# Two-layer attention network with FFN, token mixing and memory cross-attention

A Trainium2 kernel in Tile, and a series of changes to it. Each change is traced through the code, then its result is given.

The kernel keeps activations feature-major, as eight blocks of 128 features by 512 tokens, and splits the operands of the projections and logits into a high and a low float32r part, so that `mm3` sums three products in PSUM. `proj` streams weights through the three-slot pool `wp` and accumulates over up to 22 row blocks into one PSUM bank, which the vector engine then evacuates. Attention goes from `logits` in `sc` through `softmax` in SBUF and PE transposes in `pt` to `pvmul` in `pv`. `wout` adds the output projection to the residual block by block and calls `nxt`, which splits the new block, sums its squares and may store it. Tile places the semaphores, and pool slots limit how far the engines run ahead of each other.

## The inputs

The reference program's inputs, by name, type and shape:

~~~text
x: float32 [1, 512, 1024]
norm_g: float32 [2, 1024]
w_in: float32 [2, 1024, 4040]
mla_qa_g: float32 [2, 256]
mla_w_uq: float32 [2, 256, 384]
mla_kva_g: float32 [2, 128]
mla_w_ukv: float32 [2, 128, 512]
diff_lambda: float32 [2, 4, 32]
diff_subln_g: float32 [2, 64]
conv_w: float32 [2, 3, 256]
w_out: float32 [2, 1024, 1024]
rel_bias: float32 [32, 12]
final_g: float32 [1024]
mem_2: float32 [1, 256, 1024]
g_ffn1_2: float32 [1, 1024]
w_ffn1_gu_2: float32 [1, 1024, 5632]
w_ffn1_down_2: float32 [1, 2816, 1024]
g_mix_2: float32 [1, 1024]
w_in_2: float32 [1, 1024, 3072]
rel_bias_2: float32 [32, 16]
g_out_a_2: float32 [1, 768]
g_out_b_2: float32 [1, 256]
w_out_2: float32 [1, 1024, 1024]
g_cross_2: float32 [1, 1024]
g_mem_2: float32 [1, 1024]
w_cq_2: float32 [1, 1024, 1024]
w_ckv_2: float32 [1, 1024, 2048]
w_co_2: float32 [1, 1024, 1024]
g_ffn2_2: float32 [1, 1024]
w_ffn2_gu_2: float32 [1, 1024, 5632]
w_ffn2_down_2: float32 [1, 2816, 1024]
g_final_2: float32 [1024]
~~~

## The kernel

This version passes the check below. Parts that the changes do not touch are left out, as marked.

~~~python
import math
from contextlib import ExitStack
import numpy as np
import concourse.bass as bass
import concourse.tile as tile
from concourse import mybir
F32 = mybir.dt.float32
F32R = mybir.dt.float32r
I32 = mybir.dt.int32
AF = mybir.ActivationFunctionType
OP = mybir.AluOpType
AX = mybir.AxisListType
PSUM = bass.MemoryType.PSUM
DRAM = bass.MemoryType.DRAM
P = 128
S = 512
D = 1024
KT = 8
DEPTH = 2
DFF = 2816
FT = DFF // P
NMEM = 256
EPS = 1e-6
NEG = -1e30
WCH = 1024
UPITCH = 640
UCOPY = 37
_GC = {}
_n = 0
for _k, _w in (("norm0", 8), ("norm1", 8), ("qa0", 2), ("qa1", 2), ("kva0", 1), ("kva1", 1), ("sub0", 1), ("sub1", 1),
               ("conv0", 6), ("conv1", 6), ("final", 8), ("ffn1", 8), ("mix", 8), ("outa", 6), ("outb", 2),
               ("cross", 8), ("mem", 8), ("ffn2", 8), ("final2", 8)):
    _GC[_k] = (_n, _w)
    _n += _w
NG = _n
NPART = 6
YORDER = (2, 3, 0, 1, 6, 7, 4, 5)
class Net:
    def __init__(self, tc, es, A, out):
        self.tc, self.nc, self.A, self.out = tc, tc.nc, A, out
        nc = self.nc
        pool = lambda **k: es.enter_context(tc.tile_pool(**k))
        self.cst = pool(name="cst", bufs=1)
        self.xhl = pool(name="xhl", bufs=8)
        self.wp = pool(name="wp", bufs=3)
        self.wr = pool(name="wr", bufs=2)
        self.ev = pool(name="ev", bufs=3)
        self.sm = pool(name="sm", bufs=4)
        self.pj = pool(name="pj", bufs=3, space=PSUM)
        self.sc = pool(name="sc", bufs=2, space=PSUM)
        self.pt = pool(name="pt", bufs=2, space=PSUM)
        self.pv = pool(name="pv", bufs=1, space=PSUM)
        self.dr = pool(name="dr", bufs=1, space=DRAM)
        self.nw, self.wmod = 0, 0
        self.banks = []
        self.ident = self.cst.tile([P, P], F32, name="ident")
        self.gain = self.cst.tile([P, NG], F32, name="gain")
        self.ones = self.cst.tile([P, 2], F32, name="ones")
        nc.sync.dma_start(self.gain, A["gain"])
        nc.sync.dma_start(self.ident, A["ident"])
        nc.vector.memset(self.ones, 1.0)
    def g(self, name, i=0):
        c = _GC[name][0] + i
        return self.gain[:, c:c + 1]
    def urgent(self, offset=2500):
        return self.tc.high_priority(offset=offset)
    def wload(self, src, pool=None, tag="w"):
        nc = self.nc
        n = src.shape[1]
        with self.urgent(6000):
            raw = self.wr.tile([P, WCH], F32, name="raw", tag="raw")
            w = WCH if pool is None else n
            h = (pool or self.wp).tile([P, w], F32R, name="wh", tag=tag + "h")
            l = (pool or self.wp).tile([P, w], F32R, name="wl", tag=tag + "l")
            nc.sync.dma_start(raw[:, :n], src)
            nc.scalar.activation(h[:, :n], raw[:, :n], AF.Copy)
            self.nw += 1
            eng = nc.vector if self.wmod and self.nw % self.wmod == 0 else nc.gpsimd
            eng.tensor_tensor(l[:, :n], raw[:, :n], h[:, :n], op=OP.subtract)
        return h, l
    def mm3(self, ps, a, b, start, stop):
        nc = self.nc
        nc.tensor.matmul(ps, a[0], b[0], start=start, stop=False)
        nc.tensor.matmul(ps, a[0], b[1], start=False, stop=False)
        nc.tensor.matmul(ps, a[1], b[0], start=False, stop=stop)
    def pbank(self):
        p = self.banks.pop(0) if self.banks else "pj"
        return getattr(self, p).tile([P, S], F32, name=p, tag=p)
    def proj(self, src, xs, n=S):
        ps = self.pbank()
        kts = len(xs)
        w = None
        for k in range(kts):
            if k % 8 == 0:
                w = self.wload(src[:, k * P:min(kts, k + 8) * P])
            c = slice((k % 8) * P, (k % 8 + 1) * P)
            self.mm3(ps[:, :n], (w[0][:, c], w[1][:, c]), (xs[k][0][:, :n], xs[k][1][:, :n]), k == 0, k == kts - 1)
        return ps
    def proj_tok(self, srcs, xs, width, evac, toks=4):
        ws = [self.wload(s) for s in srcs]
        kc = srcs[0].shape[1] // width
        for t in range(toks):
            ps = self.pbank()
            tt = slice(t * P, (t + 1) * P)
            for k in range(len(xs)):
                w = ws[k // kc]
                c = slice((k % kc) * width, (k % kc + 1) * width)
                self.mm3(ps[:, :width], (xs[k][0][:, tt], xs[k][1][:, tt]), (w[0][:, c], w[1][:, c]),
                         k == 0, k == len(xs) - 1)
            evac(t, ps)
    def rstd(self, w, n):
        nc = self.nc
        y = self.sm.tile([P, 16], F32, name="rsy", tag="rsy")
        t = self.sm.tile([P, 16], F32, name="rst", tag="rst")
# ... lines 115 to 123 left out
    def sums(self, ps, c0, tiles, toks=4):
        for t in range(toks):
            for i, q in enumerate(tiles):
                self.nc.tensor.matmul(ps[:, c0 + t:c0 + t + 1], q[:, t * P:(t + 1) * P], self.ones[:, 0:1],
                                      start=i == 0, stop=i == len(tiles) - 1)
    def meaneps(self, ps, n, dim):
        v = self.sm.tile([P, 16], F32, name="rsv", tag="rsv")
        self.nc.vector.tensor_scalar(v[:, :n], ps, 0.5 / dim, 0.5 * EPS, op0=OP.mult, op1=OP.add)
        return v
    def bank(self, pj=False):
        if pj:
            return self.pj.tile([P, S], F32, name="pj", tag="pj")
        return self.pv.tile([P, S], F32, name="pv", tag="pv")
    def bcast(self, r, c0, toks=4, pj=False):
        ps = self.bank(pj)
        for t in range(toks):
            self.nc.tensor.transpose(ps[:, t * P:(t + 1) * P], r[:, c0 + t:c0 + t + 1].to_broadcast([P, P]), self.ident)
        return ps
    def rows(self, r, c0=0, toks=4, pool=None):
        ps = self.bcast(r, c0, toks)
        R = (pool or self.ev).tile([P, S], F32, name="R", tag="R", bufs=1)
        self.nc.scalar.activation(R[:, :toks * P], ps[:, :toks * P], AF.Copy)
        return R
    def square(self, acc, src, first, dve, scale=None, n=S):
        nc = self.nc
        kw = {} if scale is None else dict(scale=scale)
        if first:
            nc.scalar.activation(acc[:, :n], src, AF.Square, **kw)
        else:
            q = self.ev.tile([P, S], F32, name="sq", tag="sq", bufs=1)
            nc.scalar.activation(q[:, :n], src, AF.Square, **kw)
            eng = nc.vector if dve else nc.gpsimd
            eng.tensor_tensor(acc[:, :n], acc[:, :n], q[:, :n], op=OP.add)
    def acc(self, name="acc"):
        return self.ev.tile([P, S], F32, name=name, tag=name, bufs=1)
    def norm(self, acc, dim=D, toks=4, pj=False):
        ps = self.bank(pj)
        self.sums(ps, 0, acc if isinstance(acc, list) else [acc], toks)
        v = self.meaneps(ps[:, :toks], toks, dim)
        return self.rstd(v[:, :toks], toks)
    def xsplit(self, src, gcol, n=S, eng=None, cst=None):
        nc = self.nc
        h = self.xhl.tile([P, S], F32R, name="xh", tag="xh")
        l = self.xhl.tile([P, S], F32R, name="xl", tag="xl")
        sc = gcol if cst is None else cst
        nc.scalar.activation(h[:, :n], src, AF.Copy, scale=sc)
        nc.vector.scalar_tensor_tensor(l[:, :n], src, sc, h[:, :n], op0=OP.mult, op1=OP.subtract)
        return h, l
    def hl(self, h, l, src, sub=None):
        nc = self.nc
        nc.scalar.activation(h, src, AF.Copy)
        (sub or nc.gpsimd).tensor_tensor(l, src, h, op=OP.subtract)
    def evt(self, tag="ev", bufs=3, pool=None):
        return (pool or self.ev).tile([P, S], F32, name=tag, tag=tag, bufs=bufs)
    def evac_hl(self, ps, R, h, l, scale=None):
        nc = self.nc
        t = self.evt()
        n = h.shape[1]
        if scale is None:
            nc.vector.tensor_tensor(t[:, :n], ps[:, :n], R[:, :n], op=OP.mult)
        else:
            nc.vector.scalar_tensor_tensor(t[:, :n], ps[:, :n], scale, R[:, :n], op0=OP.mult, op1=OP.mult)
        self.hl(h, l, t[:, :n])
    def xload(self, src, pool=None):
        t = self.evt() if pool is None else self.evt("xo", 2, pool)
        self.nc.sync.dma_start(t, src)
        return t
    def attn_pools(self, es, qk, v, npt):
        tc = self.tc
        pool = lambda **k: es.enter_context(tc.tile_pool(reuse_waits="tile", **k))
# ... lines 194 to 199 left out
        for half, n in enumerate(npt):
            ts = []
            for i in range(n):
                hl = [self.ap.tile([P, 2 + 2 * half, 256], F32R, name=f"pt{c}{half}{i}") for c in "hl"]
                for t in hl:
                    self.nc.vector.memset(t[:, 1 + 2 * half, 0:P].bitcast(F32), 0.0)
                ts.append(hl)
            self.pts.append(ts)
        self.npt = 0
    def next_pt(self):
        self.npt += 1
        return [ts[self.npt % len(ts)] for ts in self.pts]
    def strip(self, dram, h, mask):
        nc = self.nc
        t = self.tp.tile([P, S], F32, name="strip", tag="strip")
        a = dram[:]
        nc.sync.dma_start(t, bass.AP(tensor=a.tensor, offset=a.offset + h * UCOPY * UPITCH + 127,
                                     ap=[[UPITCH - 32, 4], [UPITCH - 1, 32], [1, S]]))
        if mask:
            nc.gpsimd.memset(t[0:64, 448:512], NEG)
        return t
    def logits(self, q, k, r0, nr, qt):
        kn = P * (qt + 1)
        n = max(256, kn)
        ps = self.sc.tile([P, S], F32, name="sc", tag="sc")
        rr = slice(r0, r0 + nr)
        qq = slice(qt * P, (qt + 1) * P)
        self.mm3(ps[:, :n], (q[0][rr, qq], q[1][rr, qq]), (k[0][rr, :n], k[1][rr, :n]), True, True)
        return ps, kn
    def softmax(self, ps, kn, bias):
        nc = self.nc
        st = self.st.tile([P, S], F32, name="st", tag="st")
        nm = self.sm.tile([P, 2], F32, name="nm", tag="nm", bufs=8)
        nc.vector.tensor_tensor_reduce(st[:, :kn], ps[:, :kn], bias, -1.0, 3e38, OP.add, OP.min, nm[:, 0:1])
        nc.scalar.activation(st[:, :kn], st[:, :kn], AF.Exp, bias=nm[:, 0:1], scale=-1.0, accum_out=nm[:, 1:2])
        return st, nm
    def recip(self, nm):
        r = self.sm.tile([P, 1], F32, name="rl", tag="rl", bufs=8)
        self.nc.vector.reciprocal(r, nm[:, 1:2])
        return r
    def transp(self, st, qt, pt):
        nc = self.nc
        ps = self.pt.tile([P, S], F32, name="pt", tag="pt")
        kn = P * (qt + 1)
        for k in range(qt + 1):
            nc.tensor.transpose(ps[:, k * P:(k + 1) * P], st[:, k * P:(k + 1) * P], self.ident)
        v = ps[:, :kn].rearrange("p (a b) -> p a b", b=P)
        h, l = (t[:, 0:qt + 1, P * (qt % 2):P * (qt % 2 + 1)] for t in pt[qt // 2])
        nc.scalar.activation(h, v, AF.Copy)
        nc.vector.tensor_tensor(l, v, h, op=OP.subtract)
    def pvmul(self, pt, V, h):
        nc = self.nc
        ps = self.pv.tile([P, S], F32, name="pv", tag="pv")
        for half in range(2):
            n = 2 + 2 * half
            for k in range(n):
                w = V[:, k, h].rearrange("p a d -> p (a d)")
                for i in range(2):
                    nc.tensor.matmul(ps[:, 256 * half:256 * half + 256], w, pt[half][i][:, k],
                                     start=k == 0 and i == 0, stop=k == n - 1 and i == 1)
        return ps
    def pvout(self, ps, o, half, gate=False):
        nc = self.nc
        rr = slice(64 * half, 64 * half + 64)
        t = self.evt("po", 2, self.ap)
        nc.scalar.activation(t[rr], ps[64:P], AF.Copy)
        if gate:
            nc.vector.tensor_tensor(t[rr], ps[0:64], t[rr], op=OP.add)
            nc.gpsimd.tensor_tensor(o[rr], o[rr], t[rr], op=OP.mult)
        else:
            nc.vector.tensor_tensor(o[rr], ps[0:64], t[rr], op=OP.add)
    def head(self, q, k, r0, nr, bias, V, h, o, half, gate=False):
        nc = self.nc
        pt = self.next_pt()
        for qt in range(4):
            ps, kn = self.logits(q, k, r0, nr, qt)
            st, nm = self.softmax(ps, kn, bias(qt))
            r = self.recip(nm)
            nc.vector.tensor_scalar(st[:, :kn], st[:, :kn], r, None, op0=OP.mult)
            self.transp(st, qt, pt)
        ps = self.pvmul(pt, V, h)
        self.pvout(ps, o, half, gate)
    def vsplit(self, V, t, ps, heads, rcol=None, width=64):
        nc = self.nc
        v = ps[:, :heads * 64].rearrange("p (a d) -> p a d", a=heads)
        with self.urgent():
            if rcol is None:
                nc.scalar.activation(V[:, t, :, 0, :], v, AF.Copy)
                nc.vector.tensor_tensor(V[:, t, :, 1, :], v, V[:, t, :, 0, :], op=OP.subtract)
            else:
                nc.scalar.activation(V[:, t, :, 0, :], v, AF.Copy, scale=rcol)
                nc.vector.scalar_tensor_tensor(V[:, t, :, 1, :], v, rcol, V[:, t, :, 0, :], op0=OP.mult, op1=OP.subtract)
    def vtile(self):
        return self.vp.tile([P, 4, 4, 2, 64], F32R, name="V", tag="V")
    def qkt(self, name="qk"):
        t = self.qkp.tile([P, 2, S], F32R, name=name, tag="qk")
        return t[:, 0, :], t[:, 1, :]
    def qkproj(self, src, xs, R, scale=None):
        ps = self.proj(src, xs)
        h, l = self.qkt()
        with self.urgent():
            self.evac_hl(ps, R, h, l, scale)
        return h, l
    def bias_table(self, rel, oneh, add, heads, name):
        nc = self.nc
        rb = self.sm.tile([32, 16], F32, name="rb", tag="rb", bufs=1)
        nc.sync.dma_start(rb[:, :heads], rel)
        d0 = self.dr.tile([heads, UPITCH], F32, name=name + "u")
# ... lines 308 to 320 left out
        d1 = self.dr.tile([heads, UCOPY, UPITCH], F32, name=name)
# ... lines 322 to 324 left out
    def gate(self, src, xs, R, G):
        nc = self.nc
        ps = self.proj(src, xs)
        with self.urgent():
            nc.vector.tensor_tensor(G, ps, R, op=OP.mult)
            th = self.evt("gv", 2)
            nc.scalar.activation(th, G, AF.Tanh, scale=0.5)
            nc.vector.scalar_tensor_tensor(G, th, 1.0, G, op0=OP.add, op1=OP.mult)
    def layer(self, l, xs, acc, xold, nxt):
        with ExitStack() as es:
            return self._layer(es, l, xs, acc, xold, nxt)
    def _layer(self, es, l, xs, acc, xold, nxt):
        nc, A, tc = self.nc, self.A, self.tc
        self.attn_pools(es, 10, 2, (2, 1))
        self.gp = es.enter_context(tc.tile_pool(name="gp", bufs=8, reuse_waits="tile"))
        ap, evt = self.ap, self.evt
        W = A["w_in"][l]
        lam0 = 0.8 - 0.6 * math.exp(-0.3 * l)
        self.banks = ["pj", "pj", "pj", "sc", "sc", "pt", "pt"]
        r = self.norm(acc)
        R = self.rows(r)
        zmask = ap.tile([P, S], F32, name="zmask")
        nc.gpsimd.memset(zmask, 0.0)
        nc.gpsimd.memset(zmask[0:64, 448:512], NEG)
        rope = ap.tile([P, S], F32, name="rope")
        nc.sync.dma_start(rope, A["rope"])
        tabc = lambda t: (lambda qt: t[:, 384 - P * qt:512])
        gtile = lambda: self.gp.tile([P, S], F32, name="G", tag="G")
# ... lines 353 to 356 left out
        self.proj_tok([A["w_bv"][l, i] for i in range(2)], xs, 256,
                      lambda t, ps: self.vsplit(Vb, t, ps, 4, r[:, t:t + 1]))
        qb, kb = [], []
        for j in range(2):
            qb.append(self.qkproj(W[3 + 2 * j], xs, R, 32 ** -0.5))
            kb.append(self.qkproj(W[4 + 2 * j], xs, R))
        lp = ap.tile([P, 4, 32], F32, name="lp")
        nc.sync.dma_start(lp, A["lam"][l:l + 1].to_broadcast([P, 4, 32]))
        lt = ap.tile([P, 2, 32], F32, name="lt")
        nc.vector.tensor_tensor(lt, lp[:, 0::2], lp[:, 1::2], op=OP.mult)
        ls = ap.tile([P, 4], F32, name="ls")
        nc.vector.tensor_reduce(ls[:, 0:2], lt, axis=AX.X, op=OP.add)
        nc.scalar.activation(ls[:, 0:2], ls[:, 0:2], AF.Exp)
        nc.vector.tensor_tensor(ls[:, 2:3], ls[:, 1:2], ls[:, 0:1], op=OP.subtract)
        nc.vector.tensor_scalar(ls[:, 2:3], ls[:, 2:3], -lam0, None, op0=OP.add)
        nlam = ls[:, 2:3]
        oB = [self.gp.tile([P, S], F32, name="o", tag="o", bufs=2) for _ in range(2)]
        for h in range(4):
            T = [tabc(self.strip(self.tab1, 2 * h + m, True)) for m in range(2)]
            pt = self.next_pt()
            for qt in range(4):
                e = []
                for m in range(2):
                    ps, kn = self.logits(qb[h // 2], kb[h // 2], 32 * (2 * (h % 2) + m), 32, qt)
                    e.append(self.softmax(ps, kn, T[m](qt)))
                r0, r1 = self.recip(e[0][1]), self.recip(e[1][1])
                nc.vector.tensor_tensor(r1, r1, nlam, op=OP.mult)
                s0, s1 = e[0][0][:, :kn], e[1][0][:, :kn]
                nc.gpsimd.tensor_scalar(s0, s0, r0, 1.0, op0=OP.mult, op1=OP.mult)
                nc.vector.scalar_tensor_tensor(s0, s1, r1, s0, op0=OP.mult, op1=OP.add)
                self.transp(e[0][0], qt, pt)
            self.pvout(self.pvmul(pt, Vb, h), oB[h // 2], h % 2)
        qi = [self.qkproj(W[m], xs, R) for m in range(2)]
        ps = self.proj(W[2], xs)
        ki = self.qkp.tile([P, 2, S], F32R, name="ki", tag="qk")
        kr = gtile()
        wi = ap.tile([P, 4, 8], F32, name="wi")
        with self.urgent():
            t = evt()
            nc.vector.tensor_tensor(t, ps, R, op=OP.mult)
            nc.scalar.activation(ki[0:32, 0], t[0:32], AF.Copy)
            nc.vector.tensor_tensor(ki[0:32, 1], t[0:32], ki[0:32, 0], op=OP.subtract)
            for gq in range(1, 4):
                nc.gpsimd.dma_start(ki[32 * gq:32 * gq + 32], ki[0:32])
            pw = self.bank(True)
            for q in range(4):
                nc.tensor.transpose(pw[:, 8 * q:8 * q + 8], t[32:40, q * P:(q + 1) * P], self.ident[32:40, 32:40])
            nc.vector.tensor_scalar(wi[:].rearrange("p a b -> p (a b)"), pw[:, 0:32], 1.0 / 16, None, op0=OP.mult)
            u = evt()
            nc.vector.tensor_tensor(kr[64:96], t[64:96], rope[64:96], op=OP.mult)
            nc.vector.tensor_tensor(u[64:96], t[96:P], rope[96:P], op=OP.mult)
            nc.vector.tensor_tensor(kr[64:96], kr[64:96], u[64:96], op=OP.add)
        sel = [None] + [ap.tile([P, P * (qt + 1)], F32, name=f"sel{qt}") for qt in (1, 2, 3)]
        m8 = ap.tile([P, 8], F32, name="m8")
        kk = qkpair(ki)
        for qt in (1, 2, 3):
            a = sel[qt]
            for h in range(8):
                ps, kn = self.logits(qi[h // 4], kk, 32 * (h % 4), 32, qt)
                s = self.st.tile([P, S], F32, name="st", tag="st")
                nc.scalar.activation(s[:, :kn], ps[:, :kn], AF.Relu)
                nc.vector.scalar_tensor_tensor(a, s[:, :kn], wi[:, qt, h:h + 1],
                                               zmask[:, 384 - P * qt:512] if h == 0 else a, op0=OP.mult, op1=OP.add)
        cq = [gtile() for j in range(3)]
        sq = [evt() for j in range(3)]
        for j in range(3):
            ps = self.proj(W[7 + j], xs)
            with self.urgent():
                nc.vector.tensor_tensor(cq[j], ps, R, op=OP.mult)
                nc.scalar.activation(sq[j], cq[j], AF.Square)
        with self.urgent(1000):
            ps = self.bank(True)
            self.sums(ps, 0, sq[0:2])
            self.sums(ps, 4, sq[2:3])
            v = self.sm.tile([P, 16], F32, name="rsv", tag="rsv")
            nc.vector.tensor_scalar(v[:, 0:4], ps[:, 0:4], 0.5 / 256, 0.5 * EPS, op0=OP.mult, op1=OP.add)
            nc.vector.tensor_scalar(v[:, 4:8], ps[:, 4:8], 0.5 / 128, 0.5 * EPS, op0=OP.mult, op1=OP.add)
            rl = self.rstd(v[:, :8], 8)
        G = [None] * 8
        def gates(ms):
            for m in ms:
                G[m] = gtile()
                self.gate(W[14 + m], xs, R, G[m])
        gates((2, 3))
        cn = []
        for j in range(3):
            if j != 1:
                Rl = self.bcast(rl, 4 * (j // 2), pj=True)
            gcol = self.g(f"qa{l}", j) if j < 2 else self.g(f"kva{l}")
            nc.vector.scalar_tensor_tensor(cq[j], cq[j], gcol, Rl, op0=OP.mult, op1=OP.mult)
            h, lo = self.qkt()
            self.hl(h, lo, cq[j])
            cn.append((h, lo))
        gates((0, 1))
        ps = self.pv.tile([P, S], F32, name="pv", tag="pv")
        for j in range(2):
            q = evt("po", 2, self.ap)
            nc.scalar.activation(q, oB[j], AF.Square)
            for t in range(4):
                nc.tensor.matmul(ps[:, 8 * j + 2 * t:8 * j + 2 * t + 2], q[:, t * P:(t + 1) * P], self.half2, start=True, stop=True)
        v = self.meaneps(ps[:, 0:16], 16, 64)
        rs = self.rstd(v[:, :16], 16)
        for j in range(2):
# ... lines 460 to 462 left out
            ps = self.pv.tile([P, S], F32, name="pv", tag="pv")
# ... lines 464 to 468 left out
        kA = [self.qkp.tile([P, 2, S], F32R, name="kA", tag="qk") for i in range(4)]
# ... lines 470 to 472 left out
        for i in range(2):
            psk = self.pj.tile([P, S], F32, name="pj", tag="pj")
# ... lines 475 to 482 left out
        for t in range(4):
            ps = self.pj.tile([P, S], F32, name="pj", tag="pj")
# ... lines 485 to 489 left out
        for h in range(4):
            ps = self.pj.tile([P, S], F32, name="pj", tag="pj")
# ... lines 492 to 518 left out
        for h in range(4):
            T = self.strip(self.tab1, 8 + h, True)
            def bias(qt):
                s = T[:, 384 - P * qt:512]
                if qt == 0:
                    return s
                b = self.st.tile([P, S], F32, name="bs", tag="bs", bufs=1)
                nc.gpsimd.tensor_tensor(b[:, :P * (qt + 1)], s, sel[qt], op=OP.add)
                return b[:, :P * (qt + 1)]
            self.head(qc[h // 2], kc[h // 2], 64 * (h % 2), 64, bias, Vc, h, G[4 + h // 2], h % 2, True)
        for j in range(2):
            y = gtile()
            psc = self.proj(W[20 + 4 * j], xs)
            with self.urgent():
                nc.vector.tensor_tensor(y, psc, R, op=OP.mult)
            psh = self.proj(W[21 + 4 * j], xs)
            u = ap.tile([P, S + 2], F32, name="cu", tag="cu", bufs=1)
            with self.urgent():
                nc.vector.tensor_tensor(y, psh, y, op=OP.mult)
                nc.gpsimd.memset(u[:, 0:2], 0.0)
                nc.gpsimd.tensor_tensor(u[:, 2:], y, R, op=OP.mult)
            nc.gpsimd.tensor_scalar(y, u[:, 0:S], self.g(f"conv{l}", j), 1.0, op0=OP.mult, op1=OP.mult)
            for w in (1, 2):
                nc.vector.scalar_tensor_tensor(y, u[:, w:w + S], self.g(f"conv{l}", 2 * w + j), y, op0=OP.mult, op1=OP.add)
            nc.gpsimd.tensor_tensor(y, y, R, op=OP.mult)
            psb = self.proj(W[22 + 4 * j], xs)
            with self.urgent():
                nc.vector.tensor_tensor(y, psb, y, op=OP.mult)
            gd = evt()
            self.gate(W[23 + 4 * j], xs, R, gd)
            nc.gpsimd.tensor_tensor(y, y, gd, op=OP.mult)
            G[6 + j] = y
        ys = [self.xsplit(G[m], None, cst=0.5 * (1.0 - lam0) if m in (2, 3) else 0.5) for m in YORDER[:6]]
        self.wout(A["w_out"][l], A["w_outb"][l], ys,
                  lambda: [self.xsplit(G[m], None, cst=0.5) for m in YORDER[6:]], xold, nxt, gtile)
    def wout(self, w, wb, ys, rest, xold, nxt, tile):
        nc = self.nc
        xn = []
        for m in range(NPART):
            xo = self.xload(xold[m])
            xn.append(tile())
            ps = self.proj(w[m, :, 0:6 * P], ys)
            with self.urgent():
                nc.vector.tensor_tensor(xn[m], xo, ps, op=OP.add)
        ys = ys + rest()
        m = 0
        for n in range(NPART, 8):
            xo = self.xload(xold[n])
            xn.append(tile())
            ps = self.proj(w[n], ys)
            with self.urgent():
                nc.vector.tensor_tensor(xn[n], xo, ps, op=OP.add)
                nxt(n, xn[n])
            while m * (8 - NPART) < (n + 1 - NPART) * NPART:
                if m % 4 == 0:
                    ws = self.wload(wb[:, m * 256:min(NPART, m + 4) * 256])
                ps = self.pbank()
                for k in range(2):
                    c = slice((m % 4 * 2 + k) * P, (m % 4 * 2 + k + 1) * P)
                    self.mm3(ps, (ws[0][:, c], ws[1][:, c]), ys[6 + k], k == 0, k == 1)
                with self.urgent():
                    nc.vector.tensor_tensor(xn[m], xn[m], ps, op=OP.add)
                    nxt(m, xn[m])
                m += 1
    def ffn(self, wgu, wdown, xs, R, xold, nxt, renorm=None, last=None, mid=None):
        nc, tc = self.nc, self.tc
        self.wmod = 3
        with ExitStack() as es:
            hp = es.enter_context(tc.tile_pool(name="hid", bufs=1, reuse_waits="tile"))
            hs = []
            self.banks = ["pj", "pj", "pj", "sc", "sc", "pt", "pt"] * 8
            for j in range(FT):
                psg = self.proj(wgu[j, 0], xs)
                with self.urgent():
                    p = self.evt()
                    nc.vector.tensor_tensor(p, psg, R, op=OP.mult)
                    th = self.evt("gv", 2)
                    nc.scalar.activation(th, p, AF.Tanh, scale=0.5)
                    nc.vector.scalar_tensor_tensor(p, th, 1.0, p, op0=OP.add, op1=OP.mult)
                psu = self.proj(wgu[j, 1], xs)
                h = hp.tile([P, S], F32R, name=f"hh{j}")
                l = hp.tile([P, S], F32R, name=f"hl{j}")
                with self.urgent():
                    nc.vector.tensor_tensor(p, psu, p, op=OP.mult)
                    self.hl(h, l, p)
                hs.append((h, l))
            if mid is not None:
                mid()
            for m in range(8):
                xo = self.xload(xold[m], hp)
                if renorm is not None:
                    renorm(m, xo)
                if last is not None and m == KT - 1:
                    break
                ps = self.proj(wdown[m], hs)
                with self.urgent():
                    t = self.evt()
                    nc.vector.scalar_tensor_tensor(t, ps, 0.25, R, op0=OP.mult, op1=OP.mult)
                    xn = self.evt("xn", 2, hp)
                    nc.vector.tensor_tensor(xn, t, xo, op=OP.add)
                    nxt(m, xn)
            if last is not None:
                ws = [self.wload(wdown[m][:, k * P:min(FT, k + 8) * P]) for k in range(0, FT, 8)]
                outs = []
                for i in range(2):
                    c = slice(i * S // 2, (i + 1) * S // 2)
                    ps = self.pbank()
                    for k in range(FT):
                        w, b = ws[k // 8], slice((k % 8) * P, (k % 8 + 1) * P)
                        self.mm3(ps[:, c], (w[0][:, b], w[1][:, b]), (hs[k][0][:, c], hs[k][1][:, c]), k == 0, k == FT - 1)
                    with self.urgent():
                        t = self.evt()
                        nc.vector.scalar_tensor_tensor(t[:, c], ps[:, c], 0.25, R[:, c], op0=OP.mult, op1=OP.mult)
                        nc.vector.tensor_tensor(t[:, c], t[:, c], xo[:, c], op=OP.add)
                        nxt(m, t, c)
                        outs.append(last(c))
                for f in outs:
                    f()
            self.banks = []
    def memstats(self, mp):
        nc, A = self.nc, self.A
        macc = mp.tile([P, NMEM], F32, name="macc")
        ms = []
        for k in range(4):
            t = self.evt()
            nc.sync.dma_start(t, A["mem"][k])
            h = mp.tile([P, S], F32R, name=f"mh{k}")
            l = mp.tile([P, S], F32R, name=f"ml{k}")
# ... lines 647 to 654 left out
        rk = self.cst.tile([P, 2], F32, name="rk")
# ... lines 656 to 659 left out
    def memory(self, ms, rm, Rm):
        nc, A = self.nc, self.A
        for n in range(2):
            pss = [self.pj.tile([P, S], F32, name="pj", tag="pj") for t in range(2)]
# ... lines 664 to 673 left out
        for m in range(8):
            ps = self.proj(A["w_ck"][m], ms, NMEM)
            with self.urgent():
                nc.vector.tensor_tensor(self.memK[:, m], ps[:, :NMEM], Rm, op=OP.mult)
    def mix(self, xs, acc, xold, nxt):
        with ExitStack() as es:
            return self._mix(es, xs, acc, xold, nxt)
    def _mix(self, es, xs, acc, xold, nxt):
# ... lines 682 to 684 left out
        op = es.enter_context(self.tc.tile_pool(name="op", bufs=8, reuse_waits="tile"))
        otile = lambda: op.tile([P, S], F32, name="o", tag="o")
        mp = es.enter_context(self.tc.tile_pool(name="msp", bufs=1, reuse_waits="tile"))
        self.banks = ["pj", "pj", "pj", "sc", "sc", "pt", "pt"]
        r = self.norm(acc)
        R = self.rows(r)
        o = []
        for g in range(4):
            V = self.vtile()
# ... lines 694 to 703 left out
            for j in range(2):
                oo = otile()
                o.append(oo)
                for i in range(2):
                    T = self.strip(self.tab2, 4 * g + 2 * j + i, False)
# ... lines 709 to 723 left out
    def cross(self, xs, acc, xold, nxt):
        nc, A, tc = self.nc, self.A, self.tc
        with ExitStack() as es:
            pool = lambda **k: es.enter_context(tc.tile_pool(reuse_waits="tile", **k))
# ... lines 728 to 731 left out
            R = self.rows(r)
            ys = []
            for h in range(4):
                kT = ap.tile([P, 2, 2, NMEM], F32R, name="ckt", tag="ckt", bufs=2)
                vv = ap.tile([P, 2, 2, NMEM], F32R, name="cvt", tag="cvt", bufs=2)
# ... lines 737 to 740 left out
                for j in range(2):
                    ps = self.proj(A["w_cq"][2 * h + j], xs)
                    t = ap.tile([P, 2, S], F32R, name="cqt", tag="cqt", bufs=4)
# ... lines 744 to 746 left out
                pth = ap.tile([P, 2, S], F32R, name="cpth", tag="cpth", bufs=2)
                ptl = ap.tile([P, 2, S], F32R, name="cptl", tag="cptl", bufs=2)
                for qt in range(4):
                    ps = self.sc.tile([P, S], F32, name="sc", tag="sc")
# ... lines 751 to 753 left out
                    nm = self.sm.tile([P, 2], F32, name="nm", tag="nm", bufs=8)
                    st = stp.tile([P, NMEM], F32, name="cst", tag="cst")
# ... lines 756 to 759 left out
                    pt = self.pt.tile([P, S], F32, name="pt", tag="pt")
# ... lines 761 to 765 left out
                for j in range(2):
                    c = slice(j * P, (j + 1) * P)
                    ps = self.pv.tile([P, S], F32, name="pv", tag="pv")
                    for k in range(2):
                        self.mm3(ps, (vv[:, 0, k, c], vv[:, 1, k, c]), (pth[:, k], ptl[:, k]), k == 0, k == 1)
                    yh = ap.tile([P, S], F32R, name=f"yh{2 * h + j}")
                    yl = ap.tile([P, S], F32R, name=f"yl{2 * h + j}")
# ... lines 773 to 782 left out
    def run(self, stop=None):
        nc, A = self.nc, self.A
        self.half2 = self.cst.tile([P, 2], F32, name="half2")
# ... lines 786 to 788 left out
        gf1 = self.cst.tile([P, 8], F32, name="gf1")
        cf, c1 = _GC["final"][0], _GC["ffn1"][0]
        nc.vector.tensor_tensor(gf1, self.gain[:, cf:cf + 8], self.gain[:, c1:c1 + 8], op=OP.mult)
        X = [A["x"]] + [self.out if stop == i else self.dr.tile([KT, P, S], F32, name=f"xs{i}") for i in range(1, 6)]
# ... lines 793 to 796 left out
            def f(m, x):
                n = box["n"] = box.get("n", 0) + 1
                gcol = gname(m) if callable(gname) else self.g(gname, m)
                box["xs"][m] = self.xsplit(x, gcol)
                self.square(box["acc"], x, n == 1, n == KT)
                if two:
                    self.square(box["acc2"], x, n == 1, n == KT, scale=self.g("final", m))
                if store is not None:
                    nc.sync.dma_start(store[m], x)
            return box, f
        b = {"acc": self.acc(), "xs": []}
        with self.tc.tile_pool(name="xin", bufs=8, reuse_waits="tile") as xi:
            ts = []
            for m in range(KT):
                t = xi.tile([P, S], F32, name="xi")
# ... lines 812 to 824 left out
        with self.tc.tile_pool(name="r0p", bufs=1, reuse_waits="tile") as rp:
# ... lines 826 to 834 left out
            def renorm(m, x):
                nc.vector.scalar_tensor_tensor(x, x, self.g("final", m), R0, op0=OP.mult, op1=OP.mult)
            def mid():
                self.tab2 = self.bias_table(A["rel2"], A["oneh2"], A["add2"], 16, "tab2")
# ... lines 839 to 842 left out
        with self.tc.tile_pool(name="kvp", bufs=1, reuse_waits="tile") as kv:
            self.memK = kv.tile([P, 8, NMEM], F32, name="mk")
            self.memV = kv.tile([P, 2, D], F32, name="mv")
# ... lines 846 to 853 left out
        R = self.rows(self.norm(b5["acc"]))
        acc = self.acc()
        with self.tc.tile_pool(name="fin", bufs=1, reuse_waits="tile") as fp:
            xg = fp.tile([P, KT, S], F32, name="xg")
            sq = fp.tile([P, S], F32, name="sqlast")
            def nxt(m, x, c=slice(0, S)):
                if m == KT - 1:
                    nc.scalar.activation(sq[:, c], x[:, c], AF.Square)
                else:
                    self.square(acc, x, m == 0, False)
                nc.scalar.activation(xg[:, m, c], x[:, c], AF.Copy, scale=self.g("final2", m))
            def last(c):
# ... lines 866 to 868 left out
                R = self.evt("gv", 2)
                nc.scalar.activation(R[:, :n], ps[:, :n], AF.Copy)
                def out():
                    for m in range(KT):
                        eng = nc.gpsimd if m % 3 == 2 else nc.vector
                        eng.tensor_tensor(xg[:, m, c], xg[:, m, c], R[:, :n], op=OP.mult)
                        if m % 2:
                            nc.sync.dma_start(self.out[m - 1:m + 1, :, c].rearrange("k p s -> p k s"), xg[:, m - 1:m + 1, c])
                return out
            self.ffn(A["w_gu2"], A["w_d2"], b5["xs"], R, X[5], nxt, last=last)
def program(tc, A, out, stop=None):
    with ExitStack() as es:
        Net(tc, es, A, out).run(stop)
def _bucket1(rel):
    n = np.abs(rel)
    nf = np.maximum(n, 8).astype(np.float32)
    large = 8 + (np.log(nf / np.float32(8)) / np.float32(math.log(16)) * np.float32(8)).astype(np.int32)
    large = np.minimum(large, 15)
    return np.where(rel > 0, 16, 0) + np.where(n < 8, n, large)
def _bucket2(dist):
    n = np.maximum(dist, 0)
    nf = np.maximum(n, 1).astype(np.float32)
    large = 16 + (np.log(nf / np.float32(16)) / np.float32(math.log(128)) * np.float32(16)).astype(np.int32)
    large = np.minimum(large, 31)
    return np.where(n < 16, n, large)
def _constants():
# ... lines 895 to 913 left out
    return dict(ident=np.eye(P, dtype=f), oneh1=oneh1, oneh2=oneh2, add2=add2, rope=rope)
def _fm(w, cols=None):
    if cols is not None:
        w = w[:, cols]
    k, m = w.shape
    return np.ascontiguousarray(w.reshape(k // P, P, m // P, P).transpose(2, 1, 0, 3)).reshape(m // P, P, k)
def _tm(w, chunks):
    k, m = w.shape
    kc = k // P // chunks
    return np.ascontiguousarray(w.reshape(chunks, kc, P, m).transpose(0, 2, 1, 3)).reshape(chunks, P, kc * m)
_OFF = {}
# ... lines 925 to 930 left out
def layout(inp):
    I = {k: np.asarray(v) for k, v in inp.items()}
    A = dict(_constants())
# ... lines 934 to 937 left out
    for l in range(DEPTH):
# ... lines 939 to 941 left out
        g[f"sub{l}"] = np.concatenate([I["diff_subln_g"][l]] * 2)[:, None]
        g[f"conv{l}"] = cols(I["conv_w"][l].reshape(-1))
    for k, n in (("final", "final_g"), ("final2", "g_final_2")):
        g[k] = cols(I[n])
    for k, n in (("ffn1", "g_ffn1_2"), ("mix", "g_mix_2"), ("outa", "g_out_a_2"), ("outb", "g_out_b_2"),
                 ("cross", "g_cross_2"), ("mem", "g_mem_2"), ("ffn2", "g_ffn2_2")):
        g[k] = cols(I[n][0])
    A["gain"] = np.ascontiguousarray(np.concatenate([g[k] for k in _GC], axis=1))
    O = _OFF
    kr = O["a_krope"]
# ... lines 952 to 962 left out
    order = np.concatenate(order)
    A["w_in"] = np.stack([_fm(I["w_in"][l], order) for l in range(DEPTH)])
    A["w_cv"] = np.stack([_tm(I["w_in"][l][:, O["c_v"]], 2) for l in range(DEPTH)])
    A["w_bv"] = np.stack([_tm(I["w_in"][l][:, O["b_v"]], 2) for l in range(DEPTH)])
    uq = np.concatenate([h * 96 + np.concatenate([np.arange(96), np.arange(80, 96), np.arange(64, 80)]) for h in range(4)])
    A["w_uq"] = np.stack([_tm(I["mla_w_uq"][l][:, uq], 1)[0] for l in range(DEPTH)])
    ukv = np.concatenate([h * P + np.arange(64) for h in range(4)] + [h * P + 64 + np.arange(64) for h in range(4)])
    A["w_ukv"] = np.stack([_tm(I["mla_w_ukv"][l][:, ukv], 1)[0] for l in range(DEPTH)])
    A["lam"] = I["diff_lambda"]
    rows = np.concatenate([np.arange(m * P, (m + 1) * P) for m in YORDER])
    wo = [I["w_out"][l][rows] for l in range(DEPTH)]
    A["w_out"] = np.stack([_fm(w) for w in wo])
    A["w_outb"] = np.stack([_fm(w[768:, :NPART * P]).transpose(1, 0, 2).reshape(P, NPART * 256) for w in wo])
    A["rel1"], A["rel2"] = I["rel_bias"], I["rel_bias_2"]
    for n in (1, 2):
        w = I[f"w_ffn{n}_gu_2"][0]
        A[f"w_gu{n}"] = np.stack([_fm(w[:, :DFF]), _fm(w[:, DFF:])], axis=1)
        A[f"w_d{n}"] = _fm(I[f"w_ffn{n}_down_2"][0])
    w = I["w_in_2"][0]
    ar = np.arange
    q = np.concatenate([ar(768), 2304 + ar(256)])
    k = np.concatenate([768 + ar(768), 2560 + ar(256)])
    v = np.concatenate([1536 + ar(768), 2816 + ar(256)])
    qk = np.concatenate([np.concatenate([q[j * P:(j + 1) * P], k[j * P:(j + 1) * P]]) for j in range(8)])
    A["w_qk2"] = _fm(w, qk)
    A["w_v2"] = np.stack([_tm(w[:, v[i * 256:(i + 1) * 256]], 2) for i in range(4)])
    wo = I["w_out_2"][0]
    A["w_out2"] = _fm(wo)
    A["w_out2b"] = np.ascontiguousarray(_fm(wo[768:, :NPART * P]).transpose(1, 0, 2)).reshape(P, NPART * 256)
    A["w_cq"] = _fm(I["w_cq_2"][0])
    A["w_co"] = _fm(I["w_co_2"][0])
    A["w_ck"] = _fm(I["w_ckv_2"][0][:, :D])
    A["w_cvv"] = np.stack([_tm(I["w_ckv_2"][0][:, D + n * S:D + (n + 1) * S], 4) for n in range(2)])
    return {k: np.ascontiguousarray(v) for k, v in A.items()}
def build(arrays, stop=None):
    import concourse.bacc as bacc
    nc = bacc.Bacc("TRN2", target_bir_lowering=False, num_devices=1)
    A = {k: nc.dram_tensor(f"in_{k}_dram", v.shape, mybir.dt.from_np(v.dtype), kind="ExternalInput").ap()
         for k, v in arrays.items()}
    out = nc.dram_tensor("out_0_dram", (KT, P, S), F32, kind="ExternalOutput").ap()
    with tile.TileContext(nc, schedule_with_timeline_sim=True) as tc:
        program(tc, A, out, stop)
    return nc
def kernel(**inputs):
    from concourse.bass_utils import run_bass_kernel_spmd
    arrays = layout(inputs)
    nc = build(arrays)
    r = run_bass_kernel_spmd(nc, [{f"in_{k}_dram": v for k, v in arrays.items()}], core_ids=[0])
    got = r.results[0]["out_0_dram"]
    return np.ascontiguousarray(got.reshape(D, S).T)[None]
~~~

## The check

Each version is built for the chip and then run in the instruction-level simulator with its race detector on. The run must end, and the outputs must be finite and agree with the reference within bounds. A version can fail by a data race (a PSUM bank conflict among them), a semaphore race, a deadlock, NaN or inf, wrong values, a read of memory that it has not written, or a refusal by the build. The simulator fills memory that was never written with NaN and refuses most reads of bytes that still belong to an earlier tile. Tile gives a tile its slot at its first write; tiles of one tag take their slots in the order in which the code first writes them, while other ready work may be reordered; a deadlock over slots is found when the kernel is built.

## Change 1, to the kernel above

~~~diff
--- before.py
+++ after.py
@@ -33,7 +33,6 @@
     _GC[_k] = (_n, _w)
     _n += _w
 NG = _n
-NPART = 6
 YORDER = (2, 3, 0, 1, 6, 7, 4, 5)
 class Net:
     def __init__(self, tc, es, A, out):
@@ -554,32 +553,29 @@
     def wout(self, w, wb, ys, rest, xold, nxt, tile):
         nc = self.nc
         xn = []
-        for m in range(NPART):
+        for m in range(4):
             xo = self.xload(xold[m])
             xn.append(tile())
             ps = self.proj(w[m, :, 0:6 * P], ys)
             with self.urgent():
                 nc.vector.tensor_tensor(xn[m], xo, ps, op=OP.add)
         ys = ys + rest()
-        m = 0
-        for n in range(NPART, 8):
-            xo = self.xload(xold[n])
+        wb = self.wload(wb)
+        for m in range(4, 8):
+            xo = self.xload(xold[m])
             xn.append(tile())
-            ps = self.proj(w[n], ys)
+            ps = self.proj(w[m], ys)
             with self.urgent():
-                nc.vector.tensor_tensor(xn[n], xo, ps, op=OP.add)
-                nxt(n, xn[n])
-            while m * (8 - NPART) < (n + 1 - NPART) * NPART:
-                if m % 4 == 0:
-                    ws = self.wload(wb[:, m * 256:min(NPART, m + 4) * 256])
-                ps = self.pbank()
-                for k in range(2):
-                    c = slice((m % 4 * 2 + k) * P, (m % 4 * 2 + k + 1) * P)
-                    self.mm3(ps, (ws[0][:, c], ws[1][:, c]), ys[6 + k], k == 0, k == 1)
-                with self.urgent():
-                    nc.vector.tensor_tensor(xn[m], xn[m], ps, op=OP.add)
-                    nxt(m, xn[m])
-                m += 1
+                nc.vector.tensor_tensor(xn[m], xo, ps, op=OP.add)
+                nxt(m, xn[m])
+            m -= 4
+            ps = self.pbank()
+            for k in range(2):
+                c = slice((m * 2 + k) * P, (m * 2 + k + 1) * P)
+                self.mm3(ps, (wb[0][:, c], wb[1][:, c]), ys[6 + k], k == 0, k == 1)
+            with self.urgent():
+                nc.vector.tensor_tensor(xn[m], xn[m], ps, op=OP.add)
+                nxt(m, xn[m])
     def ffn(self, wgu, wdown, xs, R, xold, nxt, renorm=None, last=None, mid=None):
         nc, tc = self.nc, self.tc
         self.wmod = 3
@@ -972,7 +968,7 @@
     rows = np.concatenate([np.arange(m * P, (m + 1) * P) for m in YORDER])
     wo = [I["w_out"][l][rows] for l in range(DEPTH)]
     A["w_out"] = np.stack([_fm(w) for w in wo])
-    A["w_outb"] = np.stack([_fm(w[768:, :NPART * P]).transpose(1, 0, 2).reshape(P, NPART * 256) for w in wo])
+    A["w_outb"] = np.stack([_fm(w[768:, :512]).transpose(1, 0, 2).reshape(P, 1024) for w in wo])
     A["rel1"], A["rel2"] = I["rel_bias"], I["rel_bias_2"]
     for n in (1, 2):
         w = I[f"w_ffn{n}_gu_2"][0]
@@ -988,7 +984,7 @@
     A["w_v2"] = np.stack([_tm(w[:, v[i * 256:(i + 1) * 256]], 2) for i in range(4)])
     wo = I["w_out_2"][0]
     A["w_out2"] = _fm(wo)
-    A["w_out2b"] = np.ascontiguousarray(_fm(wo[768:, :NPART * P]).transpose(1, 0, 2)).reshape(P, NPART * 256)
+    A["w_out2b"] = np.ascontiguousarray(_fm(wo[768:, :512]).transpose(1, 0, 2)).reshape(P, 1024)
     A["w_cq"] = _fm(I["w_cq_2"][0])
     A["w_co"] = _fm(I["w_co_2"][0])
     A["w_ck"] = _fm(I["w_ckv_2"][0][:, :D])
~~~

The change splits `wout` evenly, so that blocks 0 to 3 instead of 0 to 5 are built in two parts, with one `wload` of `wb` made before the loop and the host packing cut to 512 columns. Two things are to be checked: whether the `wp` slots can keep `wb` through four projections without blocking their weights, and whether every block receives all eight `ys` terms before its single `nxt` call.

`wp` has `bufs=3`, so the tags `wh` and `wl` have three slots each. `wb = self.wload(wb)` comes after the four loads of `for m in range(4):`, and each later `proj` over eight `ys` loads once. `wb` keeps one slot until the last trip. The four projections share the other two, each freed when the matmuls of an earlier projection have read it. Of the reads of `wb`, those matmuls wait only for ones earlier in the code, which need no weights loaded later, so no `wp` request closes a circle. `nxt` also asks for `xh` slots while `ys` holds all eight, from block 4 on instead of block 6, but the later matmuls of `wout` do not read the new pairs, and other ready work may pass their writes.

Blocks 0 to 3 read `w[m, :, 0:6 * P]`, six terms, and stay in `xn`. After `rest()` the list has eight entries, and blocks 4 to 7 take all of them in one `proj` before `nxt(m, xn[m])`. Then `m -= 4` gives 0 to 3, `ys[6 + k]` adds the last two terms, and `nxt` follows. That is eight calls, one per block.

On the host, `_fm(w[768:, :512])` has shape (4, 128, 256). Transposed, term `k` of block `m` starts at column `(m * 2 + k) * P`, as `c` reads it, and the 1024 columns fill `WCH` exactly.

Verdict: it passes the check.

Result: the version passed the check.

## Change 2, on top of change 1

~~~diff
--- before.py
+++ after.py
@@ -410,12 +410,21 @@
         kk = qkpair(ki)
         for qt in (1, 2, 3):
             a = sel[qt]
-            for h in range(8):
-                ps, kn = self.logits(qi[h // 4], kk, 32 * (h % 4), 32, qt)
+            kn = P * (qt + 1)
+            nb = 2 if qt == 1 else 1
+            qq = slice(qt * P, (qt + 1) * P)
+            for h0 in range(0, 8, nb):
+                ps = self.sc.tile([P, S], F32, name="sc", tag="sc")
+                for h in range(h0, h0 + nb):
+                    rr = slice(32 * (h % 4), 32 * (h % 4) + 32)
+                    q = qi[h // 4]
+                    self.mm3(ps[:, (h - h0) * kn:(h - h0 + 1) * kn], (q[0][rr, qq], q[1][rr, qq]),
+                             (kk[0][rr, :kn], kk[1][rr, :kn]), True, True)
                 s = self.st.tile([P, S], F32, name="st", tag="st")
-                nc.scalar.activation(s[:, :kn], ps[:, :kn], AF.Relu)
-                nc.vector.scalar_tensor_tensor(a, s[:, :kn], wi[:, qt, h:h + 1],
-                                               zmask[:, 384 - P * qt:512] if h == 0 else a, op0=OP.mult, op1=OP.add)
+                nc.scalar.activation(s[:, :nb * kn], ps[:, :nb * kn], AF.Relu)
+                for h in range(h0, h0 + nb):
+                    nc.vector.scalar_tensor_tensor(a, s[:, (h - h0) * kn:(h - h0 + 1) * kn], wi[:, qt, h:h + 1],
+                                                   zmask[:, 384 - P * qt:512] if h == 0 else a, op0=OP.mult, op1=OP.add)
         cq = [gtile() for j in range(3)]
         sq = [evt() for j in range(3)]
         for j in range(3):
~~~

The change computes the indexer logits of heads `h0` and `h0 + 1` into the two halves of one `sc` tile when `qt` is 1, with one Relu over both. Two things are to be checked: whether the second head's `start=True` leaves the first head's finished columns intact, and whether matmuls whose `rr` slices lie in different row groups never write that bank at the same time.

At `qt` 1, `kn` is 256 and `nb` is 2, so the heads write columns 0 to 255 and 256 to 511 of a [128, 512] float32 tile: 2048 bytes per partition, one bank. The Trainium skill's page "PSUM — Partial Sum Buffer" states two things: a start clears the written bits of the whole bank but not its data, and different row tiles cannot access one bank at the same time, which software must ensure. No matmul accumulates into the first half after the second head's start, so the clearing itself destroys nothing.

With `h0` at 0, `rr` is rows 0 to 31 for head 0 and 32 to 63 for head 1: two row tiles. Both outputs span all 128 partitions, so every quadrant is shared. Head 1's first matmul directly follows head 0's `start=False, stop=stop`; the Relu reads only after both. A wait for `nc.gpsimd.dma_start(ki[32 * gq:32 * gq + 32], ki[0:32])` covers the copy of `ki`, not head 0's matmul. Nothing keeps the two apart, and they write the bank together.

Verdict: it fails with a data race.

Result: the version failed with a data race.

~~~text
PsumBankConflict: PSUM bank conflict (core 0): PE WRITE(sc_1210) and the earlier PE WRITE(sc_1210) both use PSUM bank 3, partitions 0-31, and nothing orders them: the earlier instruction is PE instruction #465 and engine PE is only synchronized with PE instructions through #454. PSUM collision: two Tensor Engine matmuls from different row tiles (stationary operands at SBUF partitions 0 and 32, tiling mode 32x128) write the same PSUM bank quadrant (partitions 0-127 and 0-127) without ordering. The PE array runs different row tiles of one tiling mode concurrently; on trn2 this is NRT error 1004 (PSUM_COLLISION) at 4 or more fp32 columns per matmul and silently wrong sums at 1-2 columns. Order the two with a semaphore wait, or put them on different banks. (neuron-cc's scheduler fences such pairs, in a pass concourse does not run; Tile serializes the accesses to each PSUM bank.)
[cut]
~~~

## Change 3, on top of change 1

This one passes the check and is taken as given; later changes start from it.

~~~diff
--- before.py
+++ after.py
@@ -220,10 +220,12 @@
     def logits(self, q, k, r0, nr, qt):
         kn = P * (qt + 1)
         n = max(256, kn)
-        ps = self.sc.tile([P, S], F32, name="sc", tag="sc")
+        if qt != 1:
+            self.scb = self.sc.tile([P, S], F32, name="sc", tag="sc")
+        ps = self.scb[:, 256:512] if qt == 1 else self.scb[:, 0:n]
         rr = slice(r0, r0 + nr)
         qq = slice(qt * P, (qt + 1) * P)
-        self.mm3(ps[:, :n], (q[0][rr, qq], q[1][rr, qq]), (k[0][rr, :n], k[1][rr, :n]), True, True)
+        self.mm3(ps, (q[0][rr, qq], q[1][rr, qq]), (k[0][rr, :n], k[1][rr, :n]), True, True)
         return ps, kn
     def softmax(self, ps, kn, bias):
         nc = self.nc
@@ -373,17 +375,20 @@
         for h in range(4):
             T = [tabc(self.strip(self.tab1, 2 * h + m, True)) for m in range(2)]
             pt = self.next_pt()
-            for qt in range(4):
-                e = []
+            for qts in ((0, 1), (2,), (3,)):
+                e = {}
                 for m in range(2):
-                    ps, kn = self.logits(qb[h // 2], kb[h // 2], 32 * (2 * (h % 2) + m), 32, qt)
-                    e.append(self.softmax(ps, kn, T[m](qt)))
-                r0, r1 = self.recip(e[0][1]), self.recip(e[1][1])
-                nc.vector.tensor_tensor(r1, r1, nlam, op=OP.mult)
-                s0, s1 = e[0][0][:, :kn], e[1][0][:, :kn]
-                nc.gpsimd.tensor_scalar(s0, s0, r0, 1.0, op0=OP.mult, op1=OP.mult)
-                nc.vector.scalar_tensor_tensor(s0, s1, r1, s0, op0=OP.mult, op1=OP.add)
-                self.transp(e[0][0], qt, pt)
+                    for qt in qts:
+                        ps, kn = self.logits(qb[h // 2], kb[h // 2], 32 * (2 * (h % 2) + m), 32, qt)
+                        e[m, qt] = self.softmax(ps, kn, T[m](qt))
+                for qt in qts:
+                    kn = P * (qt + 1)
+                    r0, r1 = self.recip(e[0, qt][1]), self.recip(e[1, qt][1])
+                    nc.vector.tensor_tensor(r1, r1, nlam, op=OP.mult)
+                    s0, s1 = e[0, qt][0][:, :kn], e[1, qt][0][:, :kn]
+                    nc.gpsimd.tensor_scalar(s0, s0, r0, 1.0, op0=OP.mult, op1=OP.mult)
+                    nc.vector.scalar_tensor_tensor(s0, s1, r1, s0, op0=OP.mult, op1=OP.add)
+                    self.transp(e[0, qt][0], qt, pt)
             self.pvout(self.pvmul(pt, Vb, h), oB[h // 2], h % 2)
         qi = [self.qkproj(W[m], xs, R) for m in range(2)]
         ps = self.proj(W[2], xs)
@@ -410,12 +415,22 @@
         kk = qkpair(ki)
         for qt in (1, 2, 3):
             a = sel[qt]
-            for h in range(8):
-                ps, kn = self.logits(qi[h // 4], kk, 32 * (h % 4), 32, qt)
+            kn = P * (qt + 1)
+            nb = 2 if qt == 1 else 1
+            qq = slice(qt * P, (qt + 1) * P)
+            for i in range(0, 8, nb):
+                hs = (i // 2, i // 2 + 4) if nb == 2 else (i,)
+                ps = self.sc.tile([P, S], F32, name="sc", tag="sc")
+                rr = slice(32 * (hs[0] % 4), 32 * (hs[0] % 4) + 32)
+                for j, h in enumerate(hs):
+                    q = qi[h // 4]
+                    self.mm3(ps[:, j * kn:(j + 1) * kn], (q[0][rr, qq], q[1][rr, qq]), (kk[0][rr, :kn], kk[1][rr, :kn]),
+                             True, True)
                 s = self.st.tile([P, S], F32, name="st", tag="st")
-                nc.scalar.activation(s[:, :kn], ps[:, :kn], AF.Relu)
-                nc.vector.scalar_tensor_tensor(a, s[:, :kn], wi[:, qt, h:h + 1],
-                                               zmask[:, 384 - P * qt:512] if h == 0 else a, op0=OP.mult, op1=OP.add)
+                nc.scalar.activation(s[:, :nb * kn], ps[:, :nb * kn], AF.Relu)
+                for j, h in enumerate(hs):
+                    nc.vector.scalar_tensor_tensor(a, s[:, j * kn:(j + 1) * kn], wi[:, qt, h:h + 1],
+                                                   zmask[:, 384 - P * qt:512] if h == 0 else a, op0=OP.mult, op1=OP.add)
         cq = [gtile() for j in range(3)]
         sq = [evt() for j in range(3)]
         for j in range(3):
~~~

## Change 4, on top of change 3

~~~diff
--- before.py
+++ after.py
@@ -418,18 +418,17 @@
             kn = P * (qt + 1)
             nb = 2 if qt == 1 else 1
             qq = slice(qt * P, (qt + 1) * P)
-            for i in range(0, 8, nb):
-                hs = (i // 2, i // 2 + 4) if nb == 2 else (i,)
+            for h0 in range(0, 8, nb):
                 ps = self.sc.tile([P, S], F32, name="sc", tag="sc")
-                rr = slice(32 * (hs[0] % 4), 32 * (hs[0] % 4) + 32)
-                for j, h in enumerate(hs):
+                for h in range(h0, h0 + nb):
+                    rr = slice(32 * (h % 4), 32 * (h % 4) + 32)
                     q = qi[h // 4]
-                    self.mm3(ps[:, j * kn:(j + 1) * kn], (q[0][rr, qq], q[1][rr, qq]), (kk[0][rr, :kn], kk[1][rr, :kn]),
-                             True, True)
+                    self.mm3(ps[:, (h - h0) * kn:(h - h0 + 1) * kn], (q[0][rr, qq], q[1][rr, qq]),
+                             (kk[0][rr, :kn], kk[1][rr, :kn]), True, True)
                 s = self.st.tile([P, S], F32, name="st", tag="st")
                 nc.scalar.activation(s[:, :nb * kn], ps[:, :nb * kn], AF.Relu)
-                for j, h in enumerate(hs):
-                    nc.vector.scalar_tensor_tensor(a, s[:, j * kn:(j + 1) * kn], wi[:, qt, h:h + 1],
+                for h in range(h0, h0 + nb):
+                    nc.vector.scalar_tensor_tensor(a, s[:, (h - h0) * kn:(h - h0 + 1) * kn], wi[:, qt, h:h + 1],
                                                    zmask[:, 384 - P * qt:512] if h == 0 else a, op0=OP.mult, op1=OP.add)
         cq = [gtile() for j in range(3)]
         sq = [evt() for j in range(3)]
~~~

The change pairs adjacent indexer heads `h0` and `h0 + 1`, in place of `h` and `h + 4`, in one `sc` tile at `qt` 1, and computes `rr` for each head. Two things are to be checked: whether the two heads' matmuls, issued from their own `rr` row groups, are kept from writing one bank together, and whether each half of `s` meets its own `wi` column.

`rr = slice(32 * (h % 4), 32 * (h % 4) + 32)` now stands inside `for h in range(h0, h0 + nb):`. The first pair at `qt` 1 reads rows 0 to 31 and then rows 32 to 63, where the version it starts from used the one `rr` of `hs[0]` for both heads. The six matmuls of the two `mm3` calls go to one `sc` tile, one 2 KiB bank, over all 128 partitions. Between head 0's third matmul and head 1's first stands no reader of the tile; the Relu follows the sixth.

The Trainium skill's page "TensorE: Matmul & The Clock Gate" states that matmuls in distinct row groups run concurrently, starting within about 4 ns. The Trainium skill's page "PSUM — Partial Sum Buffer" states that such writes into one bank and quadrant collide, and that software must order them. No wait here names head 0's matmul, so the bank is written by both at once.

The scaling pairs correctly: `(h - h0) * kn` gives 0 and 256, and `wi[:, qt, h:h + 1]` uses the same `h`. The collision precedes that reading.

Verdict: it fails with a data race.

Result: the version failed with a data race.

~~~text
PsumBankConflict: PSUM bank conflict (core 0): PE WRITE(sc_1202) and the earlier PE WRITE(sc_1202) both use PSUM bank 3, partitions 0-31, and nothing orders them: the earlier instruction is PE instruction #458 and engine PE is only synchronized with PE instructions through #440. PSUM collision: two Tensor Engine matmuls from different row tiles (stationary operands at SBUF partitions 0 and 32, tiling mode 32x128) write the same PSUM bank quadrant (partitions 0-127 and 0-127) without ordering. The PE array runs different row tiles of one tiling mode concurrently; on trn2 this is NRT error 1004 (PSUM_COLLISION) at 4 or more fp32 columns per matmul and silently wrong sums at 1-2 columns. Order the two with a semaphore wait, or put them on different banks. (neuron-cc's scheduler fences such pairs, in a pass concourse does not run; Tile serializes the accesses to each PSUM bank.)
[cut]
~~~
